# A change to a kernel

A Trainium2 kernel in raw Bass. Each change is traced through the code before it is run; then its result is given, and at the end why.

## The inputs

From the reference program:

~~~python
D_MODEL = 1024
BATCH = 1
SEQ = 1024
DEPTH = 1
DEC_BATCH = 1
DEC_SEQ = 256
PAST_LEN = 128
F32 = jnp.float32
HEAD_DIM = 64
MIX_WIDTH = D_MODEL
N_HEADS_A = MIX_WIDTH // (2 * HEAD_DIM)
WIDTH_A = N_HEADS_A * HEAD_DIM
N_HEADS_B = MIX_WIDTH // (2 * HEAD_DIM)
N_KV_B = N_HEADS_B // 4
WIDTH_B = N_HEADS_B * HEAD_DIM
KV_WIDTH_B = N_KV_B * HEAD_DIM
IN_COLS = 3 * WIDTH_A + WIDTH_B + 2 * KV_WIDTH_B
SPLITS = (WIDTH_A, 2 * WIDTH_A, 3 * WIDTH_A, 3 * WIDTH_A + WIDTH_B, 3 * WIDTH_A + WIDTH_B + KV_WIDTH_B)
DILATED_PATTERNS = ((128, 1), (512, 4), (2048, 16))
ROPE_THETA = 500000.0
ROPE_DIMS_A = HEAD_DIM // 4
AXIAL_THETA = 10000.0
GRID_W = 64
Q_BLOCK = 128
N_GROUPS = 4
EXPERTS_PER_GROUP = 8
N_EXPERTS = N_GROUPS * EXPERTS_PER_GROUP
TOP_K_IN_GROUP = 2
D_EXPERT = D_MODEL // 2
MOE_BLOCK = 128
EPS = 1e-6
NEG = -1e30
kernel_name = 'hybrid_dilated_axial_hmoe_encoder'
_drawn_inputs = setup_inputs
def setup_inputs(seed: int = 0) -> dict:
    key = jax.random.key(seed)
    ks = jax.random.split(key, 26)
    D = D_MODEL
    nrm = jax.random.normal
    return {
        'x_prompt': nrm(ks[0], (BATCH, SEQ, D), F32),
        'x_sample': nrm(ks[1], (DEC_BATCH, DEC_SEQ, D), F32),
        'c_prompt': nrm(ks[2], (BATCH, D), F32),
        'c_sample': nrm(ks[3], (DEC_BATCH, D), F32),
        'ln1_g': 1.0 + 0.05 * nrm(ks[4], (DEPTH, D), F32),
        'ln2_g': 1.0 + 0.05 * nrm(ks[5], (DEPTH, D), F32),
        'w_ada': 0.5 * D ** -0.5 * nrm(ks[6], (DEPTH, D, 6 * D), F32),
        'b_ada': 0.02 * nrm(ks[7], (DEPTH, 6 * D), F32),
        'w_in': D ** -0.5 * nrm(ks[8], (DEPTH, D, IN_COLS), F32),
        'w_out': MIX_WIDTH ** -0.5 * nrm(ks[9], (DEPTH, MIX_WIDTH, D), F32),
        'qn_g': 1.0 + 0.05 * nrm(ks[10], (DEPTH, HEAD_DIM), F32),
        'kn_g': 1.0 + 0.05 * nrm(ks[11], (DEPTH, HEAD_DIM), F32),
        'on_a_g': 1.0 + 0.05 * nrm(ks[12], (DEPTH, WIDTH_A), F32),
        'on_b_g': 1.0 + 0.05 * nrm(ks[13], (DEPTH, WIDTH_B), F32),
        'w_rg': D ** -0.5 * nrm(ks[14], (DEPTH, D, N_GROUPS), F32),
        'b_rg': 0.01 * nrm(ks[15], (DEPTH, N_GROUPS), F32),
        'w_re': D ** -0.5 * nrm(ks[16], (DEPTH, D, N_EXPERTS), F32),
        'b_re': 0.01 * nrm(ks[17], (DEPTH, N_EXPERTS), F32),
        'w1': D ** -0.5 * nrm(ks[18], (DEPTH, N_EXPERTS, D, D_EXPERT), F32),
        'w3': D ** -0.5 * nrm(ks[19], (DEPTH, N_EXPERTS, D, D_EXPERT), F32),
        'w2': D_EXPERT ** -0.5 * nrm(ks[20], (DEPTH, N_EXPERTS, D_EXPERT, D), F32),
        'lnf_g': 1.0 + 0.05 * nrm(ks[21], (D,), F32),
        'w_adaf': 0.5 * D ** -0.5 * nrm(ks[22], (D, 2 * D), F32),
        'b_adaf': 0.02 * nrm(ks[23], (2 * D,), F32),
    }
def setup_inputs(seed=0):
    import zlib
    import numpy as np
    out = dict(_drawn_inputs(seed))
    spreads = {}
    factors = {'ln1_g': 4.974,
     'ln2_g': 3.299,
     'qn_g': 8.0,
     'kn_g': 8.0,
     'on_a_g': 4.43,
     'on_b_g': 4.625,
     'b_rg': 37.895,
     'b_re': 8.0}
    for name, (base, spread) in spreads.items():
        noise = np.random.default_rng([zlib.crc32(name.encode()), seed]).standard_normal(out[name].shape)
        drawn = base * np.exp(spread * noise) if base else spread * noise
        out[name] = jnp.asarray(drawn.astype(out[name].dtype))
    for name, factor in factors.items():
        out[name] = (out[name] * factor).astype(out[name].dtype)
    return out
~~~

## The kernel

This version passes the check below. Parts that the changes do not touch are left out, as marked.

~~~python
from contextlib import ExitStack
import numpy as np
import concourse.bass as bass
from concourse import mybir
F32 = mybir.dt.float32
F32R = mybir.dt.float32r
BF16 = mybir.dt.bfloat16
I32 = mybir.dt.int32
ALU = mybir.AluOpType
ACT = mybir.ActivationFunctionType
AX = mybir.AxisListType
P = 128
D = 1024
KC = D // P
S0, S1 = 1024, 256
T = S0 + S1
NT = T // P
NT0 = S0 // P
HD = 64
NHA = NHB = 8
# ... lines 21 to 26 left out
HALF = 512
SCALE = HD ** -0.5
VW = HD + 1
BW = HD + 2
VA = NHA * VW
WIN = 256
NOV = (2 * T) // P - 1
NBLK = NE + NOV
NRAW, NEXTRA = 12, 8
BLOCKS = [(0, 512), (512, 1024), (1024, 1536), (1536, 2048), (2048, 2304)]
# ... lines 37 to 63 left out
    def sb(self, name, shape, dt=F32):
        return self.ctx.enter_context(self.nc.sbuf_tensor(f"{self.prefix}_{name}", shape, dt))
# ... lines 66 to 77 left out
def stage_modulation(nc, retired, w_hi, w_lo, cT, first, x_all, c_all, w_ada, b_ada, ln1_g, w_in, rope_tab, qn_g, kn_g, mods):
# ... lines 79 to 83 left out
    with ExitStack() as ctx:
        m = Memory(nc, ctx, "mod", retired)
        ring = m.sb("ring", [P, NR, WHALF])
        c_sb, norm_w, row = first.sh1[0:2, :], first.a1[0:2, :], first.x[0:2]
# ... lines 88 to 193 left out
def stage_projection(nc, retired, w_hi, w_lo, cT, first, x_all, mods, rope_tab, w_ada, b_ada, w_adaf, b_adaf, ln2_g, lnf_g, q_dram, k_dram, v_dram):
    CW, KS, NR = 256, 4, 2
    with ExitStack() as ctx:
# ... lines 197 to 208 left out
        tp = m.ps("tp", (P, D))
# ... lines 210 to 215 left out
        staged, stored = m.sems("staged", 5), m.sems("stored", 5)
        bank_read = copied[:3] + squared[3:]
        LAST = NT - 1
        PLACE = (slice(0, 512), slice(512, 1024), None, slice(1024, 1536), slice(1536, 1792))
# ... lines 220 to 224 left out
        row, norm_w = m.sb("row", [2, 2, CW]), m.sb("norm_w", [2, CW])
        pm = [m.ps(f"pm{i}", (P, HALF)) for i in range(2)]
        PLACES = [(t, n) for t in range(NT) for n in ((3, 4, 0, 1, 2) if t == LAST else (0, 1, 2, 3, 4))]
        PLACE_OF = {place: g for g, place in enumerate(PLACES)}
# ... lines 229 to 241 left out
        def _(sp):
# ... lines 243 to 254 left out
            def load_bias(i):
# ... lines 256 to 260 left out
                sp.dma_start(row[:, i % 2, :], b[cols].unsqueeze(0).to_broadcast([2, CW])).then_inc(bias_loaded[i % 2], 16)
# ... lines 262 to 265 left out
            def store_row(i):
# ... lines 267 to 271 left out
                sp.dma_start(mods[:, 2 + v, part * CW:(part + 1) * CW], row[:, i % 2, :]).then_inc(row_stored, 16)
# ... lines 273 to 276 left out
            def body(t, b, u, s_next, last):
# ... lines 278 to 281 left out
                if peeled and t == NT0 - 2:
                    sp.wait_ge(h_ready, NT0)
                    first.load_mods(sp, mods, 1)
                for n in order(last):
# ... lines 286 to 293 left out
                    if n == 4:
                        sp.wait_ge(staged[4], t + 2)
                        sp.dma_start(k_dram[bass.ts(t, P), WA:WA + 128], stage[:, 1536:1664]).then_inc(stored[4], 16)
                        sp.dma_start(v_dram[bass.ts(t, P), VA:VA + 128], stage[:, 1664:1792]).then_inc(stored[4], 16)
# ... lines 298 to 303 left out
                    rows = values[:].rearrange("p h d -> p (h d)") if n == 2 else stage[:, PLACE[n]]
                    sp.dma_start(dst[bass.ts(t, P), c:c + w], rows).then_inc(stored[n], 16)
# ... lines 306 to 308 left out
            for n in range(4):
                sp.wait_ge(stored[n], 16 * (NT + 1))
            sp.wait_ge(stored[4], 32 * (NT + 1))
# ... lines 312 to 335 left out
        def _(act):
            def square(t, b, u):
                act.wait_ge(x_loaded[b], (u + 1) * 16)
                if not isinstance(t, int) or t:
                    act.wait_ge(tp_ready, t)
                act.activation(h[:], x[:, b, :], ACT.Square, scale=D ** -0.5, accum_out=ss[:, b:b + 1]).then_inc(ss_ready, 1)
            def split_hi(t, b):
                act.wait_ge(tp_ready, t + 1)
                act.copy(hT_hi[:, b].rearrange("p k t -> p (k t)")[:, 0:HALF], tp[:, 0:HALF])
                act.copy(hT_hi[:, b].rearrange("p k t -> p (k t)")[:, HALF:D], tp[:, HALF:D]).then_inc(hi_ready, 1)
            square(0, 0, 0)
            split_hi(0, 0)
            def body(t, b, u, s_next, last):
                if not last:
                    square(t + 1, 1 - b, u + b)
                for n in order(last):
                    lo, hi = BLOCKS[n]
                    act.wait_ge(proj_ready[n], t + 1)
                    act.wait_ge(stored[n], (t + 1) * (16 if n < 4 else 32))
                    if n == 2:
                        act.copy(values[:, :, 0:HD], pp[PLACE_OF[t, n] % 4][:].rearrange("p (h d) -> p h d", d=HD)).then_inc(copied[n], 1)
                    else:
                        act.copy(stage[:, PLACE[n]], pp[PLACE_OF[t, n] % 4][:, 0:hi - lo]).then_inc(copied[n], 1)
                    if n >= 3:
                        w = (512, 128)[n - 3]
                        act.wait_ge(staged[7 - n], t + 1)
                        act.activation(sq[:, 0:w], pp[PLACE_OF[t, n] % 4][:, 0:w], ACT.Square, scale=HD ** -0.5).then_inc(squared[n], 1)
                    if n == 2 and not last:
                        split_hi(t + 1, 1 - b)
            for n in range(5):
                act.sem_inc(stored[n], 16 if n < 4 else 32)
# ... lines 367 to 369 left out
        def _(dve):
# ... lines 371 to 395 left out
            def norm_b(t, b, u, n, last):
# ... lines 397 to 414 left out
                for c in range(2):
                    step = dve.tensor_tensor(s5[:, :, :, c, :], v5[:, :, :, 1 - c, :],
# ... lines 417 to 449 left out
        def _(pe):
            def transposes(t):
# ... lines 452 to 456 left out
                mm.then_inc(tp_ready, 1)
# ... lines 458 to 472 left out
            def body(t, b, u, s_next, last):
                pe.wait_ge(hT_ready, t + 1)
                for n in order(last):
                    lo, hi = BLOCKS[n]
                    if PLACE_OF[t, n] >= 4:
                        t0, n0 = PLACES[PLACE_OF[t, n] - 4]
                        pe.wait_ge(bank_read[n0], t0 + 2)
                    for k in range(KC):
                        for a, w in ((hT_hi, w_hi), (hT_hi, w_lo), (hT_lo, w_hi)):
                            mm = pe.matmul(pp[PLACE_OF[t, n] % 4][:, 0:hi - lo], a[:, b, k, :], w[:, k, lo:hi],
# ... lines 483 to 503 left out
        for t in range(2):
            sp.dma_start(self.raw[:, KC + 2 + t, :], x_all[t * P:(t + 1) * P, :]).then_inc(self.x_loaded[t], 16)
    def load_o(self, sp, o_dram):
        for t in range(2):
            sp.dma_start(self.raw[:, KC + t, :], o_dram[t * P:(t + 1) * P, :]).then_inc(self.o_loaded[t], 16)
def stage_dilated(nc, retired, ahead, kT_b, kL_b, v2_b, parts_b, qT_b, ident_f, ident, fold, q_dram, k_dram, v_dram, count_tab, branches, y_dram):
# ... lines 510 to 516 stand in the diff
    with ExitStack() as ctx:
        m = Memory(nc, ctx, "dil", retired)
        flat = ahead.raw[:].rearrange("p s d -> p (s d)")
        sizes = (NT * 2 * P, NT * 2 * P, 7 * WIN, WIN, (NT0 + 1) * VA)
        q, k, counts, zeros, v_near = (flat[:, sum(sizes[:i]):sum(sizes[:i + 1])] for i in range(len(sizes)))
        q, k = (z.rearrange("p (t n) -> p t n", n=2 * P) for z in (q, k))
        counts, v_near = counts.rearrange("p (n w) -> p n w", w=WIN), v_near.rearrange("p (t h d) -> p t h d", h=NHA, d=VW)
        far_k, far_l = m.sb("far_k", [P, 2, 4, WIN], F32R), m.sb("far_l", [P, 2, 4, WIN], F32R)
        parts_k = m.sb("parts_k", [P, 2, NT, 4, HD], F32R)
        parts_q = m.sb("parts_q", [P, 2, NT, 2, HD], F32R)
        qT, kT, kL = m.sb("qT", [P, 2, T], F32R), m.sb("kT", [P, 2, KW], F32R), m.sb("kL", [P, 2, KW], F32R)
        v_far, v_sam = m.sb("v_far", [P, NT0, NHA, VW]), m.sb("v_sam", [P, 2, NHA, VW])
        s, prob, pT = m.sb("s", [P, 2, 2, WIN]), m.sb("prob", [P, 2, 2, WIN]), m.sb("pT", [P, 2, 4, P])
        ob = m.sb("ob", [P, 2, STEPS, 2, BW])
        warm = m.sb("warm", [P, 1])
        sc = [m.ps(f"sc{i}") for i in range(2)]
        tp = [m.ps(f"tp{i}") for i in range(2)]
        op = [m.ps(f"op{i}") for i in range(2)]
        gp = [m.ps(f"gp{i}") for i in range(2)]
        names = ("id_made", "id_ready", "zeros_made", "pads_made", "zeros_stored", "counts_loaded", "v_loaded", "kv_loaded",
                 "qb_loaded", "k_hi", "q_hi", "k_lo", "q_lo", "b_hi", "b_lo", "turned", "turn_kept", "scores_ready", "masked",
                 "exped", "tp_ready", "pT_kept", "pv_ready", "o_kept")
        (id_made, id_ready, zeros_made, pads_made, zeros_stored, counts_loaded, v_loaded, kv_loaded, qb_loaded, k_hi, q_hi,
         k_lo, q_lo, b_hi, b_lo, turned, turn_kept, scores_ready, masked, exped, tp_ready, pT_kept, pv_ready, o_kept
# ... lines 541 to 546 stand in the diff
                   (1, "low", 4), (None, "k", NT0), (None, "low", NT0)]
        def far_copy(h, i):
            what, t0, w = turns(i)
            dst = (far_k, far_l)[what][:, h % 2, :, t0 * P // 4:(t0 + w) * P // 4]
            return dst, gp[(NGR * h + i) % 2][:, 0:w * P].rearrange("p (m c) -> p c m", c=4)
        def turns_at(i):
            return range((3 * i + 1) // 2, (3 * i + 4) // 2) if i < 6 else ()
        def turns_b_at(i):
            return range(i, i + 1) if i < 7 else range(2 * i - 7, 2 * i - 5)
        @block.sync
        def _(sp):
            def load_heads(hp):
                cols, at = slice(hp * P, (hp + 1) * P), slice(hp % 2 * P, (hp % 2 + 1) * P)
                if hp >= 2:
                    sp.wait_ge(k_lo, 2 * hp - 2)
                    sp.wait_ge(q_lo, 2 * hp - 2)
# ... lines 563 to 565 left out
            sp.dma_start(counts.rearrange("p n w -> p (n w)"), count_tab).then_inc(counts_loaded, 16)
# ... lines 567 to 569 left out
            sp.dma_start(v_near[:, 1:NT0].rearrange("p t h d -> p t (h d)"), va[64:S0 - 64, :].rearrange("(t p) n -> p t n", p=P)
                         ).then_inc(v_loaded, 16)
            sp.dma_start(v_near[0:64, NT0].rearrange("p h d -> p (h d)"), va[S0 - 64:S0, :]).then_inc(v_loaded, 16)
# ... lines 573 to 575 left out
            sp.dma_start(v_sam[:].rearrange("p t h d -> p t (h d)"), va[S0:T, :].rearrange("(t p) n -> p t n", p=P)
                         ).then_inc(v_loaded, 16)
            load_heads(1)
            for h in range(NHA):
# ... lines 580 to 584 left out
                    sp.dma_start(k[:, :, 0:P], k_dram[:, WA:WA + P].rearrange("(t p) n -> p t n", p=P)).then_inc(kv_loaded, 16)
                    sp.wait_ge(q_lo, 6)
                    sp.dma_start(q[:, :, 0:P], v_dram[:, VA:VA + P].rearrange("(t p) n -> p t n", p=P)).then_inc(kv_loaded, 16)
                if h == 6:
                    sp.wait_ge(q_lo, 8)
                    sp.dma_start(q[:, 0:4, P:2 * P], q_dram[0:P, WA:2 * WA].rearrange("p (t n) -> p t n", n=P)).then_inc(qb_loaded, 16)
                for g in range(2):
# ... lines 592 to 598 stand in the diff
                        sp.wait_ge(zeros_made, 1)
                    first, end = NE + (h - 1) * NOV // (NHA - 2), NE + h * NOV // (NHA - 2)
# ... lines 601 to 607 stand in the diff
            make_identity(nc, pool, ident_f, id_made)
            pool.memset(v_near[:, 0], 0.0).then_inc(pads_made, 1)
            pool.memset(v_near[:, NT0], 0.0).then_inc(pads_made, 1)
            pool.memset(zeros[:], 0.0).then_inc(zeros_made, 1)
            for h in range(NHA):
                cols = slice(h % 4 * HD, (h % 4 + 1) * HD)
                pool.wait_ge(k_hi, h + 1)
# ... lines 615 to 628 left out
            for kv in range(NKVB):
                step = pool.tensor_tensor(v2_b[:, :, kv, 1, :], q[:, :, kv * HD:(kv + 1) * HD], v2_b[:, :, kv, 0, :].bitcast(F32),
                                          ALU.subtract)
            step.then_inc(b_lo, 1)
        @block.scalar
        def _(act):
            def split_hi(h):
                cols = slice(h % 4 * HD, (h % 4 + 1) * HD)
# ... lines 637 to 639 left out
                for c in range(2):
                    step = act.copy(parts_k[:, h % 2, :, c, :], k[:, :, cols])
                step.then_inc(k_hi, 1)
                act.wait_ge(q_loaded[h // 2], 16)
                act.copy(parts_q[:, h % 2, :, 0, :], q[:, :, cols]).then_inc(q_hi, 1)
            def split_hi_b(kv):
                act.wait_ge(kv_loaded, 32)
                act.wait_ge(turned, NGR * (NHA - 1 + kv))
                for c in range(2):
                    step = act.copy(parts_k[:, kv, :, c, :], k[:, :, kv * HD:(kv + 1) * HD])
                step.then_inc(b_hi, 1)
                if kv == 0:
                    act.wait_ge(qb_loaded, 16)
                    act.copy(parts_b[:, :, 0, :].rearrange("p (t a) d -> p t a d", a=2), q[:, 0:4, P:2 * P].rearrange("p t (a d) -> p t a d", d=HD)).then_inc(b_hi, 1)
                    return
                for i in range(NKVB):
                    step = act.copy(v2_b[:, :, i, 0, :], q[:, :, i * HD:(i + 1) * HD])
                step.then_inc(b_hi, 1)
            def keep_turned(h, i):
                n = NGR * h + i
                what, t0, w = turns(i)
# ... lines 661 to 666 stand in the diff
                c = SAMPLE if t0 == NT0 else PAD + t0 * P
                if t0 < NT0:
                    act.copy(*far_copy(h, i))
                if what == 0:
                    act.copy(kT[:, h % 2, c:c + w * P], gp[n % 2][:, 0:w * P]).then_inc(turn_kept, 1)
                else:
                    act.copy(kL[:, h % 2, c:c + w * P], gp[n % 2][:, 0:w * P]).then_inc(turn_kept, 1)
            def keep_turned_b(i):
                n = NGR * NHA + i
                kv, what, t0 = TURNS_B[i]
                act.wait_ge(turned, n + 1)
                if what == "q":
                    act.copy(qT_b[:].rearrange("p h t -> p (h t)"), gp[n % 2][:]).then_inc(turn_kept, 1)
                    return
                dst = kT_b if what == "k" else kL_b
                if kv is None:
                    act.copy(dst[:, :, S0:T], gp[n % 2][:].rearrange("p (k t) -> p k t", k=NKVB)).then_inc(turn_kept, 1)
                else:
                    act.copy(dst[:, kv, t0 * P:(t0 + 4) * P], gp[n % 2][:]).then_inc(turn_kept, 1)
            def exp(n):
                h, i = divmod(n, STEPS)
                act.wait_ge(masked, n + 1)
                if n >= 2:
                    act.wait_ge(tp_ready, n - 1)
                for x in range(2):
                    step = act.activation(prob[:, n % 2, x, :], s[:, n % 2, x, :], ACT.Exp, bias=ob[:, h % 2, i, x, HD + 1:BW], scale=-1.0)
                step.then_inc(exped, 1)
            act.wait_ge(zeros_made, 1)
            act.activation(warm[:], zeros[:, 0:1], ACT.Exp)
            split_hi(0)
            act.wait_ge(pads_made, 5)
            for i in range(NGR):
                keep_turned(0, i)
            split_hi(1)
            exp(0)
            for n in range(LAST):
                h, i = divmod(n, STEPS)
                if n + 1 < LAST:
                    exp(n + 1)
                if h + 1 < NHA:
# ... lines 707 to 713 left out
                if i == 4:
                    if h + 2 < NHA:
                        split_hi(h + 2)
                    elif h + 2 == NHA:
                        split_hi_b(0)
        @block.vector
        def _(dve):
            dve.wait_ge(id_made, 2)
            dve.tensor_copy(ident[:], ident_f[:]).then_inc(id_ready, 1)
            dve.tensor_tensor(fold[:], ident_f[:, 0:HD], ident_f[:, HD:P], ALU.add).then_inc(id_ready, 1)
            dve.memset(parts_k[:, :, :, 3, :].bitcast(F32), 0.0).then_inc(pads_made, 1)
            for z in (kT, kL):
                dve.memset(z[:, :, 0:PAD].bitcast(F32), 0.0)
                dve.memset(z[:, :, PAD + S0:SAMPLE].bitcast(F32), 0.0).then_inc(pads_made, 1)
            def mask(n):
                h, i = divmod(n, STEPS)
# ... lines 730 to 736 stand in the diff
                for x in range(2):
                    if i == NT0:
                        table = 5 + x
                    elif x == 0:
                        table = 0 if i == 0 else 2 if i == NT0 - 1 else 1
                    else:
                        table = 3 + i // 4
                    step = dve.tensor_tensor_reduce(s[:, n % 2, x, :], sc[n % 2][:, x * WIN:(x + 1) * WIN], counts[:, table, :], -SCALE, 3e38,
                                                    ALU.add, ALU.min, ob[:, h % 2, i, x, HD + 1:BW])
                step.then_inc(masked, 1)
            def keep_pT(n):
                dve.wait_ge(tp_ready, n + 1)
                if n >= 2:
                    dve.wait_ge(pv_ready, n - 1)
                dve.tensor_copy(pT[:, n % 2].rearrange("p c t -> p (c t)"), tp[n % 2][:]).then_inc(pT_kept, 1)
            def keep_o(g):
                h, j = divmod(g, 3)
                dve.wait_ge(pv_ready, 3 * (g + 1))
                dve.tensor_copy(ob[:, h % 2, 3 * j:3 * j + 3, :, 0:VW],
# ... lines 756 to 766 left out
        def _(pe):
            def turn(h, i):
                n = NGR * h + i
                what, t0, w = turns(i)
                pe.wait_ge(q_lo if what == 2 else k_lo if what else k_hi, h + 1)
                if n >= 2:
                    pe.wait_ge(turn_kept, n - 1)
                for t in range(w):
                    if what == 2:
                        src = parts_q[:, h % 2, t0 + t].rearrange("p a d -> p (a d)")
                    elif what == 0:
                        src = parts_k[:, h % 2, t0 + t, 0:2].rearrange("p a d -> p (a d)")
                    else:
                        src = parts_k[:, h % 2, t0 + t, 2:4].rearrange("p a d -> p (a d)")
                    mm = pe.transpose(gp[n % 2][:, t * P:(t + 1) * P].bitcast(F32R), src, ident[:])
                mm.then_inc(turned, 1)
            def turn_b(i):
                n = NGR * NHA + i
                kv, what, t0 = TURNS_B[i]
                pe.wait_ge(b_lo, 2 if what == "q" else 1 if kv == 0 else 3)
                pe.wait_ge(turn_kept, n - 1)
                for j in range(4):
                    of, t = (j // 2, NT0 + j % 2) if kv is None else (kv, t0 + j)
                    if what == "q":
                        src = parts_b[:, j].rearrange("p a d -> p (a d)")
                    elif what == "k":
# ... lines 793 to 795 left out
                    mm = pe.transpose(gp[n % 2][:, j * P:(j + 1) * P].bitcast(F32R), src, ident[:])
                mm.then_inc(turned, 1)
            def scores(n):
                h, i = divmod(n, STEPS)
                b = h % 2
                if i == 0:
                    pe.wait_ge(turn_kept, NGR * (h + 1))
                if n >= 2:
                    pe.wait_ge(masked, n - 1)
                for x in range(2):
# ... lines 806 to 821 stand in the diff
                if n >= 2:
                    pe.wait_ge(pT_kept, n - 1)
                for j in range(4):
                    mm = pe.transpose(tp[n % 2][:, j * P:(j + 1) * P], prob[:, n % 2, j // 2, (j % 2) * P:(j % 2 + 1) * P], ident_f[:])
                mm.then_inc(tp_ready, 1)
            def values(n):
                h, i = divmod(n, STEPS)
                g = n // 3
                pe.wait_ge(pT_kept, n + 1)
                if n == 0:
                    pe.wait_ge(v_loaded, 16 * 6)
                if n % 3 == 0 and g >= 2:
                    pe.wait_ge(o_kept, g - 1)
                for x in range(2):
                    c = (2 * (n % 3) + x) * VW
                    for j in range(2):
                        if i == NT0:
# ... lines 839 to 843 left out
                        mm = pe.matmul(op[g % 2][:, c:c + VW], pT[:, n % 2, 2 * x + j, :], v, start=(j == 0), stop=(j == 1))
# ... lines 845 to 851 left out
            for n in range(LAST):
                h, i = divmod(n, STEPS)
# ... lines 854 to 856 left out
                if h + 1 < NHA:
# ... lines 858 to 865 left out
def stage_grouped(nc, retired, ahead, w_out, on_a_g, on_b_g, x_all, kT, kL, v2, parts0, qT0, ident_f, ident, fold, q_dram, branches, o_dram):
    near_dram, far_dram = branches
    G = NHB // NKVB
    TILES = (0, 1, 2, NT0, 3, 4, NT0 + 1, 5, 6, 7)
    MAIN = [tile < NT0 for tile in TILES]
    UNITS = [(t, kv) for t in range(NT) for kv in range(NKVB)]
    STEPS = [(u, hh) for u, (t, _) in enumerate(UNITS) for hh in (range(G) if MAIN[t] else (None,))]
    LAST, NU = len(STEPS), len(UNITS)
    FIRST_OF = {u: min(n for n, (w, _) in enumerate(STEPS) if w == u) for u in range(NU)}
    END_OF = {u: max(n for n, (w, _) in enumerate(STEPS) if w == u) + 1 for u in range(NU)}
# ... lines 876 to 881 left out
    with ExitStack() as ctx:
        m = Memory(nc, ctx, "gqa", retired)
        q = m.sb("q", [P, 2, WA])
        parts, qT = (parts0, m.sb("parts", [P, NHB, 2, HD], F32R)), (qT0, m.sb("qT", [P, G, P], F32R))
        s, prob = m.sb("s", [P, 2, S0]), m.sb("prob", [P, 2, S0])
# ... lines 887 to 890 left out
        near, far = m.sb("near", [P, 2, NHA, BW]), m.sb("far", [P, 2, NHA, BW])
# ... lines 892 to 895 left out
        sc = [m.ps(f"sc{i}", (P, S0)) for i in range(2)]
        tp = [m.ps(f"tp{i}") for i in range(2)]
        ot, gp = m.ps("ot"), m.ps("gp")
# ... lines 899 to 902 left out
        tp_ready, hi_kept, lo_kept = m.sems("tp_ready", 2), m.sems("hi_kept", 2), m.sems("lo_kept", 2)
        q_loaded, stored, joined, parts_loaded = (m.sems("q_loaded", 2), m.sems("stored", 2), m.sems("joined", 2),
# ... lines 905 to 921 left out
        def _(sp):
            def load_q(t):
                sp.dma_start(q[:, t % 2, :], q_dram[TILES[t] * P:(TILES[t] + 1) * P, WA:2 * WA]).then_inc(q_loaded[t % 2], 16)
            def load_branches(t):
                rows = slice(TILES[t] * P, (TILES[t] + 1) * P)
                sp.dma_start(near[:, t % 2], near_dram[rows]).then_inc(parts_loaded[t % 2], 16)
                if MAIN[t]:
                    sp.dma_start(far[:, t % 2], far_dram[rows]).then_inc(parts_loaded[t % 2], 16)
# ... lines 930 to 933 left out
            for t in range(NT):
                if t == 4:
                    for b in range(2):
                        sp.wait_ge(joined[b], 16)
                        sp.wait_ge(stored[b], 16)
# ... lines 939 to 949 left out
                sp.dma_start(o_dram[TILES[t] * P:(TILES[t] + 1) * P, WA:2 * WA], o[:, t % 2, 1, :]).then_inc(stored[t % 2], 16)
            for b in range(2):
                sp.wait_ge(stored[b], 16 * (NT // 2))
                sp.wait_ge(joined[b], 16 * (NT // 2))
        @block.gpsimd
        def _(pool):
# ... lines 956 to 965 left out
            def join(t):
# ... lines 967 to 972 left out
                pool.tensor_tensor(near[:, b, :, 0:VW], near[:, b, :, 0:VW], far[:, b, :, 0:VW], ALU.add).then_inc(summed, 1)
            def divide(t):
# ... lines 975 to 978 left out
                pool.tensor_tensor(o[:, b, 0, :].rearrange("p (h d) -> p h d", d=HD), near[:, b, :, 0:HD],
                                   rsum[:].unsqueeze(2).to_broadcast([P, NHA, HD]), ALU.mult).then_inc(merged, 1)
# ... lines 981 to 1000 left out
        def _(act):
            def exp(n):
                u, hh = STEPS[n]
                act.wait_ge(masked, n + 1)
                if n >= 2:
                    act.wait_ge(tp_ready[1], n - 1)
                if hh is not None:
                    act.activation(prob[:, n % 2, :], s[:, n % 2, :], ACT.Exp, bias=neg_max[:, u % 2, hh:hh + 1], scale=-1.0,
                                   accum_out=den[:, u % 4, hh:hh + 1]).then_inc(exped, 1)
                    return
                for j in range(G):
                    c = slice(j * S1, (j + 1) * S1)
                    step = act.activation(prob[:, n % 2, c], s[:, n % 2, c], ACT.Exp, bias=neg_max[:, u % 2, j:j + 1], scale=-1.0,
                                          accum_out=den[:, u % 4, j:j + 1])
                step.then_inc(exped, 1)
            def keep_hi(n):
                u, hh = STEPS[n]
                for half in range(2):
                    act.wait_ge(tp_ready[half], n + 1)
                    if hh in (0, None) and u >= 2 and half == 0:
                        act.wait_ge(pv_ready, u - 1)
                    act.copy(*halves(p_hi, u, hh, half)).then_inc(hi_kept[half], 1)
            def keep_q(n):
                for kind, u in shared_at(n):
                    if kind != "fold":
                        act.wait_ge(used, TURN[kind, u] + 1)
                        act.copy(qT[u % 2][:].rearrange("p h t -> p (h t)"), gp[:]).then_inc(qT_kept, 1)
            def weigh(t):
# ... lines 1029 to 1031 left out
                act.activation(weight[:], gap[:], ACT.Exp).then_inc(weighted, 1)
            def keep_oT(u):
# ... lines 1034 to 1036 left out
                act.copy(oT[:, u % 2].rearrange("p h t -> p (h t)"), ot[:]).then_inc(oT_kept, 1)
# ... lines 1038 to 1051 left out
        def _(dve):
            dve.wait_ge(consts, 2)
            def mask(n):
                u, hh = STEPS[n]
                dve.wait_ge(scores_ready, n + 1)
                if n >= 2:
                    dve.wait_ge(exped, n - 1)
                for j in (range(G) if hh is None else (hh,)):
                    c = slice(j * S1, (j + 1) * S1) if hh is None else slice(0, S0)
                    w = S1 if hh is None else S0
                    step = dve.tensor_tensor_reduce(s[:, n % 2, c], sc[n % 2][:, c], zero[:].to_broadcast([P, w]), -SCALE, 3e38,
                                                    ALU.add, ALU.min, neg_max[:, u % 2, j:j + 1])
                step.then_inc(masked, 1)
            def keep_lo(n):
                u, hh = STEPS[n]
                for half in range(2):
                    dve.wait_ge(hi_kept[half], n + 1)
                    lo, src = halves(p_lo, u, hh, half)
                    hi, _ = halves(p_hi, u, hh, half)
                    dve.tensor_tensor(lo, src, hi.bitcast(F32), ALU.subtract).then_inc(lo_kept[half], 1)
            def rden_of(u):
                if u >= 2:
                    dve.wait_ge(o_ready, u - 1)
                dve.wait_ge(exped, END_OF[u])
                dve.reciprocal(rden[:, u % 2, :], den[:, u % 4, :]).then_inc(rden_ready, 1)
            def take_o(u):
# ... lines 1078 to 1080 left out
                if t >= 2:
                    dve.wait_ge(stored[t % 2], 16 * (t // 2))
# ... lines 1083 to 1085 left out
            def gaps(t):
# ... lines 1087 to 1090 left out
                dve.tensor_tensor(low[:], near[:, b, :, HD + 1], far[:, b, :, HD + 1], ALU.min).then_inc(lowest, 1)
# ... lines 1092 to 1094 left out
            def sums(t):
# ... lines 1096 to 1102 left out
                dve.reciprocal(rsum[:], near[:, b, :, HD]).then_inc(rsum_ready, 1)
# ... lines 1104 to 1143 left out
        def _(pe):
            def scores(n):
# ... lines 1146 to 1161 left out
                mm.then_inc(scores_ready, 1)
            def p_transposes(n):
                pe.wait_ge(exped, n + 1)
                c = NT0 // 2
                for half in range(2):
# ... lines 1167 to 1170 left out
                    mm.then_inc(tp_ready[half], 1)
            def values(u, part, of):
# ... lines 1173 to 1179 left out
                lo, hi = part * n_ch // of, (part + 1) * n_ch // of
# ... lines 1181 to 1224 left out
def stage_output(nc, retired, ahead, w1, w3, logits, o_dram, x_all, mods, w_rg, b_rg, w_re, b_re,
                 x1, h2_dram):
    NL = NG + NE
    with ExitStack() as ctx:
# ... lines 1229 to 1240 left out
        tp, tp2 = m.ps("tp", (P, D)), m.ps("tp2", (P, D))
# ... lines 1242 to 1305 left out
        def _(act):
# ... lines 1307 to 1313 left out
            def split_hi(t, b):
                act.wait_ge(tp_ready, t + 1)
                for c in (0, HALF):
                    step = act.copy(oT_hi[:, b].rearrange("p k t -> p (k t)")[:, c:c + HALF], tp[:, c:c + HALF])
                step.then_inc(oT_hi_ready, 1)
            def keep_h2T(t):
                act.wait_ge(tp2_ready, t + 1)
                for c in (0, HALF):
                    step = act.copy(h2T[:].rearrange("p k t -> p (k t)")[:, c:c + HALF], tp2[:, c:c + HALF])
# ... lines 1323 to 1429 left out
def stage_route(nc, retired, extra, extra_loaded, xg, x_loaded, h2_dram, w2, w3, logits, gates, slots, tokens, overflow):
# ... lines 1431 to 1433 left out
    with ExitStack() as ctx:
# ... lines 1435 to 1443 left out
        rows = m.sb("rows", [P, 2], I32)
# ... lines 1445 to 1455 left out
        before = m.sb("before", [P, NT + 1, NE], BF16)
# ... lines 1457 to 1463 left out
        tp = m.ps("tp")
        own_sem, consts, subbed, exped, d_ready, e_ready, sel_ready, pos_ready, places_ready, tokens_ready, tokens_kept, rows_ready, blk_ready = (
# ... lines 1466 to 1492 left out
        def _(sp):
            for n in range(NEXTRA):
                w, k = (w2[0], FE // P) if n < NEXTRA // 2 else (w3[1], KC)
                rows = slice(n, n + 1) if n < NEXTRA // 2 else slice(2 * n - NEXTRA, 2 * n - NEXTRA + 2)
# ... lines 1497 to 1505 left out
        def _(dve):
# ... lines 1507 to 1535 left out
            for t in range(NT):
                step = dve.tensor_tensor(before[:, t + 1, :], before[:, t, :], sel[:, t, :], ALU.add)
# ... lines 1538 to 1603 left out
def stage_experts(nc, retired, xg, x_loaded, ident, raw, raw_loaded, extra, extra_loaded, tokens, overflow, h2_dram, w1, w3, w2, y_dram):
    FC = FE // P
    CH, NSPL = D, 6
    with ExitStack() as ctx:
        m = Memory(nc, ctx, "exp", retired)
        w_hi, w_lo = m.sb("w_hi", [P, NSPL, CH], F32R), m.sb("w_lo", [P, NSPL, CH], F32R)
        rows = m.sb("rows", [P, 2], I32)
# ... lines 1611 to 1615 left out
        py, txp = m.ps("py", (P, D)), m.ps("txp", (P, D))
# ... lines 1617 to 1731 left out
        def _(act):
# ... lines 1733 to 1744 left out
            def split_hT(e):
                act.wait_ge(th_ready, e + 1)
                act.copy(hT_hi[:].rearrange("p k t -> p (k t)"), thp[:]).then_inc(hT_hi_ready, 1)
# ... lines 1748 to 1752 left out
            def keep_y(e):
                act.wait_ge(used, number(e + 1, 7) + 1)
                act.wait_ge(y_stored, 16 * (e + 1))
                act.copy(y[:], py[:]).then_inc(y_kept, 1)
# ... lines 1757 to 1782 left out
            def over(j):
# ... lines 1784 to 1786 left out
                act.copy(y[:], py[:]).then_inc(o_y_kept, 1)
# ... lines 1788 to 1917 left out
def stage_combine(nc, retired, raw, ident, gates, slots, x1, y_dram, mods, out):
    NY, NM, AHEAD = 3, 3, 4
    with ExitStack() as ctx:
# ... lines 1921 to 1930 left out
        stored, g2_loaded, last_loaded = m.sems("stored", 2), m.sems("g2_loaded", 2), m.sems("last_loaded", 2)
# ... lines 1932 to 1939 left out
        def _(sp):
            def store(t):
                sp.wait_ge(res_ready, t + 1)
                sp.dma_start(out[t * P:(t + 1) * P, :], res[:, t % 2, :]).then_inc(stored[t % 2], 16)
# ... lines 1944 to 1948 left out
            for b in range(2):
                sp.wait_ge(stored[b], 16 * (NT // 2))
# ... lines 1951 to 1971 left out
        def _(act):
            for t in range(NT):
                for i in range(2):
                    step = act.activation(gate[:, t, i, :], ident[:], ACT.Copy, scale=gates[:, i, t:t + 1])
                step.then_inc(gate_ready, 1)
# ... lines 1977 to 1988 left out
        def _(dve):
# ... lines 1990 to 2001 left out
            for t in range(NT):
# ... lines 2003 to 2007 left out
                if t >= 2:
                    dve.wait_ge(stored[t % 2], t // 2 * 16)
# ... lines 2010 to 2025 left out
def hybrid_encoder_kernel(nc, x_all, c_all, ln1_g, ln2_g, w_ada, b_ada, w_in, w_out, qn_g, kn_g, on_a_g, on_b_g,
# ... lines 2027 to 2044 left out
    with ExitStack() as ctx:
        m = Memory(nc, ctx, "kv", retired)
        kT, kL, v2 = m.sb("kT", [P, NKVB, T], F32R), m.sb("kL", [P, NKVB, T], F32R), m.sb("v2", [P, NT, NKVB, 2, HD], F32R)
        partsB, qTB = m.sb("parts", [P, NHB, 2, HD], F32R), m.sb("qT", [P, NHB // NKVB, P], F32R)
        ident_f, ident, fold = ahead.ident, m.sb("ident", [P, P], F32R), m.sb("fold", [P, HD])
        stage_dilated(nc, retired, ahead, kT, kL, v2, partsB, qTB, ident_f, ident, fold, q, k, v, count_tab, branches, y)
        stage_grouped(nc, retired, ahead, w_out, on_a_g, on_b_g, x_all, kT, kL, v2, partsB, qTB, ident_f, ident, fold, q, branches, o)
# ... lines 2052 to 2070 left out
def rope_table():
# ... lines 2072 to 2076 left out
    for S in (S0, S1):
        pos = np.arange(S)
        c, s = angles(pos, HD // 4, 500000.0)
        cr, sr = angles(pos // 64, HD // 2, 10000.0)
        cc, sc = angles(pos % 64, HD // 2, 10000.0)
        parts.append(np.concatenate([c, c, -s, s, cr, cr, cc, cc, -sr, sr, -sc, sc], axis=1))
    return np.concatenate(parts).astype(np.float32)
def count_table():
    def counted(delta, patterns, valid=True):
        times = sum(((delta % dil == 0) & (np.abs(delta) <= reach)).astype(np.float64) for dil, reach in patterns) * valid
# ... lines 2087 to 2093 stand in the diff
_LAYER = ("ln1_g", "ln2_g", "w_ada", "b_ada", "w_in", "w_out", "qn_g", "kn_g", "on_a_g", "on_b_g", "w_rg", "b_rg", "w_re",
          "b_re", "w1", "w3", "w2")
_FINAL = ("lnf_g", "w_adaf", "b_adaf")
def kernel(**inputs):
    import concourse.bacc as _bacc
    from concourse.bass_utils import run_bass_kernel_spmd as _run
    arrays = {
# ... lines 2101 to 2115 left out
    return y[None, :S0], y[None, S0:]
~~~

## The check

Each version is built for the chip and then run in the instruction-level simulator with its race detector on. The run must end, and the outputs must be finite and agree with the reference within bounds. A version can fail by a data race, a semaphore race, a deadlock, NaN or inf, wrong values, a read of memory that it has not written, or a refusal by the build. The simulator fills memory that was never written with NaN and refuses most reads of bytes that still belong to an earlier tile.

## Change 1, to the kernel above

~~~diff
--- before.py
+++ after.py
@@ -510,7 +510,7 @@
     near_dram, far_dram = branches
     HP, STEPS = NHA // 2, NT0 + 1
     LAST = NHA * STEPS
-    PAD = 64
+    PAD, STORES = 64, 16 * 7
     KW = PAD + S0 + PAD + S1
     SAMPLE = PAD + S0 + PAD
     NGR = STEPS
@@ -541,6 +541,8 @@
          ) = (m.sem(n) for n in names)
         q_loaded, k_loaded, stored = m.sems("q_loaded", HP), m.sems("k_loaded", HP), m.sems("stored", 2)
         block = m.block()
+        def by_class(b):
+            return qT[:, b, 0:S0].rearrange("p (c m) -> p c m", c=4)
         def turns(i):
             return i // 3, 4 * (i % 3), min(4, NT - 4 * (i % 3))
         TURNS_B = [(0, "k", 0), (0, "k", 4), (0, "low", 0), (0, "low", 4), (0, "q", 0), (1, "k", 0), (1, "k", 4), (1, "low", 0),
@@ -592,7 +594,9 @@
                     sp.wait_ge(o_kept, 3 * h + 2 + g)
                     sp.dma_start(far_dram[g * 512:(g + 1) * 512, h, :].rearrange("(p c) d -> p c d", c=4),
                                  ob[:, b, 4 * g:4 * g + 4, 1, :]).then_inc(stored[b], 16)
-                sp.dma_start(near_dram[0:S0, h, :].rearrange("(t p) d -> p t d", p=P), ob[:, b, 0:NT0, 0, :]).then_inc(stored[b], 16)
+                for c in range(4):
+                    sp.dma_start(near_dram[0:S0, h, :].rearrange("(t m c) d -> c m t d", m=P // 4, c=4)[c],
+                                 ob[c * P // 4:(c + 1) * P // 4, b, 0:NT0, 0, :]).then_inc(stored[b], 16)
                 sp.dma_start(near_dram[S0:T, h, :].rearrange("(t p) d -> p t d", p=P), ob[:, b, NT0, :, :]).then_inc(stored[b], 16)
                 if 1 <= h < NHA - 1:
                     if h == 1:
@@ -601,7 +605,7 @@
                     sp.dma_start(y_dram[first * P:end * P, :].rearrange("(p b) (r d) -> p (b r) d", p=P, d=WIN),
                                  zeros[:].unsqueeze(1).to_broadcast([P, (end - first) * D // WIN, WIN])).then_inc(zeros_stored, 16)
             for b in range(2):
-                sp.wait_ge(stored[b], 64 * (NHA // 2))
+                sp.wait_ge(stored[b], STORES * (NHA // 2))
             sp.wait_ge(zeros_stored, 16 * (NHA - 2))
         @block.gpsimd
         def _(pool):
@@ -661,6 +665,10 @@
                 act.wait_ge(turned, n + 1)
                 if i == 0 and h >= 2:
                     act.wait_ge(scores_ready, STEPS * (h - 1))
+                if what == 2 and t0 < NT0:
+                    act.copy(by_class(h % 2)[:, :, t0 * P // 4:(t0 + w) * P // 4],
+                             gp[n % 2][:, 0:w * P].rearrange("p (m c) -> p c m", c=4)).then_inc(turn_kept, 1)
+                    return
                 if what == 2:
                     act.copy(qT[:, h % 2, t0 * P:(t0 + w) * P], gp[n % 2][:, 0:w * P]).then_inc(turn_kept, 1)
                     return
@@ -730,7 +738,7 @@
                 if n == 0:
                     dve.wait_ge(counts_loaded, 16)
                 if i == 0 and h >= 2:
-                    dve.wait_ge(stored[h % 2], 64 * (h // 2))
+                    dve.wait_ge(stored[h % 2], STORES * (h // 2))
                 dve.wait_ge(scores_ready, n + 1)
                 if n >= 2:
                     dve.wait_ge(exped, n - 1)
@@ -806,16 +814,16 @@
                     near_keys = slice(SAMPLE, SAMPLE + WIN) if i == NT0 else slice(i * P, i * P + WIN)
                     hi, lo = kT[:, b, near_keys], kL[:, b, near_keys]
                     if i == NT0:
-                        rows = slice(S0 + x * P, S0 + (x + 1) * P)
+                        rows = qT[:, b, S0 + x * P:S0 + (x + 1) * P]
                     elif x == 0:
-                        rows = slice(i * P, (i + 1) * P)
+                        rows = by_class(b)[:, :, i * P // 4:(i + 1) * P // 4]
                     else:
                         g, c = divmod(i, 4)
-                        rows = slice(g * 512 + c, (g + 1) * 512, 4)
+                        rows = by_class(b)[:, c, g * P:(g + 1) * P]
                         hi, lo = far_k[:, b, c, :], far_l[:, b, c, :]
                     out = sc[n % 2][:, x * WIN:(x + 1) * WIN]
-                    pe.matmul(out, qT[:, b, rows], hi, start=True, stop=False)
-                    mm = pe.matmul(out, qT[:, b, rows], lo, start=False, stop=True)
+                    pe.matmul(out, rows, hi, start=True, stop=False)
+                    mm = pe.matmul(out, rows, lo, start=False, stop=True)
                 mm.then_inc(scores_ready, 1)
             def p_transposes(n):
                 pe.wait_ge(exped, n + 1)
@@ -2087,7 +2095,8 @@
         return np.where(times > 0, np.log(np.maximum(times, 1)) / SCALE, -1e30)
     key, row = np.arange(WIN)[None, :], np.arange(P)[:, None]
     near, far, every = [(1, 64)], [(1, 64), (4, 256)], [(1, 64), (4, 256), (16, 1024)]
-    tables = [counted(key - 64 - row, near, ok) for ok in (key >= 64, key >= 0, key < WIN - 64)]
+    mixed_row = 4 * (row % 32) + row // 32
+    tables = [counted(key - 64 - mixed_row, near, ok) for ok in (key >= 64, key >= 0, key < WIN - 64)]
     tables += [counted(key - P * g - row, far) for g in range(2)]
     tables += [counted(key - P * g - row, every) for g in range(2)]
     return np.concatenate(tables, axis=1).astype(np.float32)
~~~

### Trace

1. The hunks, in order.
- `PAD, STORES = 64, 16 * 7` adds a constant.
- `by_class(b)` gives a `[P, 4, 256]` view of `qT[:, b, 0:S0]`.
- The near store of each head becomes four DMAs from 32-partition slices of `ob`, each incrementing `stored[b]`.
- The final wait on `stored[b]` uses `STORES * (NHA // 2)`.
- `keep_turned` gets a branch for query turns of main tokens: PSUM bank `gp[n % 2]` to `qT`, incrementing `turn_kept`.
- `mask` waits for `STORES * (h // 2)`.
- `scores` takes its stationary operand from `by_class` for main tokens.
- `count_table` permutes the rows of tables 0, 1 and 2 with `mixed_row`.

2. Constant and view. `KW`, `SAMPLE` and `NGR` still use `PAD` = 64. `qT` is `[P, 2, 1280]`, and `qT[:, b, 0:1024]` split as `(c m)` with c=4 gives m=256: class c sits at columns 256c to 256c+255. The view stays below column 1024, so the sample queries at 1024 to 1279 are not in it. No new buffer is added.

3. Query writes. `turns(i)` gives what=2 for i=6, 7, 8 with t0=0, 4, 8 and w=4, 4, 2.
- i=6: destination columns m 0:128 of each class, shape `[P, 4, 128]`. The source `gp[n % 2][:, 0:512]` as `p (m c) -> p c m` is `[P, 4, 128]`. Local token 4m+c goes to class c, place m.
- i=7: destination m 128:256, holding tokens 512 + 4m' + c, which is place 128+m'. Correct.
- i=8: t0=8 equals `NT0`, so the new branch is not taken and the old copy writes columns 1024:1280.

Together they write all 1280 columns. Each path increments `turn_kept` once and then returns, so the count of 9 per head holds. The PSUM source has a step of 4 fp32 elements, which ScalarE may read at any multiple of its element size; the destination is SBUF F32R, as in the old copy. Only one bank is read.

4. Can a `qT` write overtake a reader of the old head? The write for head h uses slot h%2, last read by head h-2, whose steps end at 9(h-1). `act.wait_ge(scores_ready, STEPS * (h - 1))` at i=0 covers that: for h=2 it waits for 9, for h=7 for 54. The later i=6 copy is on the same ScalarE queue after that wait. For the readers, `pe.wait_ge(turn_kept, NGR * (h + 1))` requires all nine turns. Since the whole slot is gated both ways, changing the order of columns inside it opens nothing.

5. Score operands.
- Near, x=0, i=0: `by_class(b)[:, :, 0:32]`, shape `[P, 4, 32]`. Flat column 32c+m is token 4m+c.
- i=3: m 96:128, token 384+4m'+c. i=7: m 224:256, token 896 to 1023.
- Far, i=5: g=1, c=1, m 128:256, token 512+4r+1. The old slice `512+1 : 1024 : 4` gave the same tokens in the same order, so the far key tables 3 and 4 need no permutation.
- i=8: the natural sample slices, both x.

`far_k` and `far_l` selection is unchanged.

6. Is `[P, 4, 32]` legal as a stationary operand? Strides are 256 and 1, so it cannot be folded to one dimension. Dim 0 still steps one partition, and the Trainium skill's SBUF page describes an operand as a start address with step and count pairs in a 4-D layout, so the pattern fits the encoding; step 256 fits 16 bits. There are 128 columns, matching the 128 output partitions. Whether the builder's own matmul check counts the product of free dims is not shown by the printed lines. This stays a small residual risk; the later dims never leave the `qT` row.

7. Masks. Output partition r = 32c+m should stand for local token 4m+c. `mixed_row = 4 * (row % 32) + row // 32` gives exactly that: row 0 is 0, row 31 is 124, row 32 is 1, row 127 is 127. `mask` uses tables 0, 1, 2 only for x=0 with i<8. The sample step uses 5+x and far uses 3+i//4; both keep `row`. The shape is still `[128, 1]` against `[1, 256]`, so the table layout stays seven windows. The `ok` conditions depend on the key alone. Key place j at step i is token 128i+j-64, so delta is j-64-token, matching.

8. Downstream of the scores. The row maximum goes to `ob[:, h % 2, i, x, HD + 1:BW]`, per partition; `exp` reads it per partition. The transposes put keys on partitions and rows in columns; `values` returns rows to partitions in the same order. `keep_o` copies the PSUM rows to `ob` without mixing partitions. So `ob[32c+m, b, i, 0, :]` holds token 128i+4m+c throughout, numerator, sum and maximum alike.

9. Near store. `"(t m c) d -> c m t d"` with m=32, c=4 infers t=8, and `[c]` leaves `[32, 8, 66]`, element (m, t) at token 128t+4m+c. The source `ob[32c:32c+32, b, 0:8, 0, :]` is `[32, 8, 66]` with BW=66. They match. Partition is dim 0 alone on the SBUF side; the last dim is contiguous on both. The four DMAs write disjoint tokens and cover 0 to 1023. The far store `(p c)` with i=4g+c is still right, and the sample store is unchanged. Row order in `near_dram` is therefore natural, as `load_branches` expects.

10. Store timing. The near DMAs are issued after `sp.wait_ge(o_kept, 3 * h + 3)` from g=1, which is all three groups of the head, nine steps. Every slot 0 to 8 has landed in `ob`. The maximum columns were written by `mask`, which precedes exp, transpose and value matmul through waits, so they are ordered as well.

11. Semaphore counts. Per head: 2 far, 4 near, 1 sample = 7 DMAs, 112, which is `STORES`. At h=2 `mask` waits for `stored[0]` >= 112; at h=7 for `stored[1]` >= 336; at the end 448. Could increments of a later head fill the earlier count? Head 2's stores need `o_kept` >= 8, which follows from steps of head 2 that the mask wait gates. So only the seven DMAs of head 0 can be in that count, and the full sum means each has landed. Both printed waits on this stage's `stored` were changed; unseen lines are not judged.

12. Deadlock. SP issues the four DMAs without any new wait, so the cycle mask, PE, `keep_o`, SP, mask keeps its shape. The local name `c` in the SP loop is not read afterwards in the printed lines.

13. Weighing. The permutation is consistent across `qT`, the near tables and the store, the far order is preserved, and the counts agree. The riskiest new access is the near stationary operand `by_class(b)[:, :, i * P // 4:(i + 1) * P // 4]`; its ordering is closed by `pe.wait_ge(turn_kept, NGR * (h + 1))`, and its meaning by `mixed_row`. What remains is a builder refusal of the two-level pattern, which seems unlikely. The forecast is a pass.

Verdict before the run: it passes the check (chance of passing: 88 in 100).

### Result

The version was refused by the build.

~~~text
AssertionError: matmul: the stationary operand (lhsT) lowers to [[2560, 128], [256, 4], [1, 32]], which must be a [K, M] pattern with exactly one free dimension (got 3 dims including the partition dim); slice or rearrange lhsT so its free dims merge (the compiler back end: "RHS AP can only have one free dimension")
  line 2058, in hybrid_encoder_kernel: stage_dilated(nc, retired, ahead, kT, kL, v2, partsB, qTB, ident_f, ident, fold, q, k, v, count_tab, branches, y)
  line 774, in stage_dilated: @block.tensor
  line 858, in _: scores(0)
  line 825, in scores: pe.matmul(out, rows, hi, start=True, stop=False)
~~~

## Trying a fix

The message gives the first near operand's pattern: 128 partitions, then [256, 4] and [1, 32], two free dims where the builder takes one. It comes from `by_class(b)[:, :, i * P // 4:(i + 1) * P // 4]`, which the change introduced: class step 256, 32 columns each. Step 6 noticed the two levels but left the builder's rule as a small risk. The far operand is contiguous and fits. One repair is a class order in which both reads are single progressions. Within each 512-token group, order columns as class, m, tile: position 128c + 4m + t. A far class is then 128 adjacent columns, and a near tile has step 4. Near rows stay 32c + m; far rows become 4m + t, so the far tables and stores must follow. This needs no second query buffer.

~~~diff
--- before.py
+++ after.py
@@ -511,5 +511,5 @@
     HP, STEPS = NHA // 2, NT0 + 1
     LAST = NHA * STEPS
-    PAD, STORES = 64, 16 * 7
+    PAD, STORES = 64, 16 * 13
     KW = PAD + S0 + PAD + S1
     SAMPLE = PAD + S0 + PAD
@@ -543,5 +543,5 @@
         block = m.block()
         def by_class(b):
-            return qT[:, b, 0:S0].rearrange("p (c m) -> p c m", c=4)
+            return qT[:, b, 0:S0].rearrange("p (n r) -> p n r", r=P)
         def turns(i):
             return i // 3, 4 * (i % 3), min(4, NT - 4 * (i % 3))
@@ -593,6 +593,7 @@
                 for g in range(2):
                     sp.wait_ge(o_kept, 3 * h + 2 + g)
-                    sp.dma_start(far_dram[g * 512:(g + 1) * 512, h, :].rearrange("(p c) d -> p c d", c=4),
-                                 ob[:, b, 4 * g:4 * g + 4, 1, :]).then_inc(stored[b], 16)
+                    for t in range(4):
+                        sp.dma_start(far_dram[g * 512 + t * P:g * 512 + (t + 1) * P, h, :].rearrange("(m c) d -> m c d", c=4),
+                                     ob[t:P:4, b, 4 * g:4 * g + 4, 1, :]).then_inc(stored[b], 16)
                 for c in range(4):
                     sp.dma_start(near_dram[0:S0, h, :].rearrange("(t m c) d -> c m t d", m=P // 4, c=4)[c],
@@ -667,6 +668,8 @@
                     act.wait_ge(scores_ready, STEPS * (h - 1))
                 if what == 2 and t0 < NT0:
-                    act.copy(by_class(h % 2)[:, :, t0 * P // 4:(t0 + w) * P // 4],
-                             gp[n % 2][:, 0:w * P].rearrange("p (m c) -> p c m", c=4)).then_inc(turn_kept, 1)
+                    for c in range(4):
+                        step = act.copy(by_class(h % 2)[:, t0 + c, :].rearrange("p (m t) -> p m t", t=4),
+                                        gp[n % 2][:, 0:w * P].rearrange("p (t m c) -> p c m t", t=4, c=4)[:, c])
+                    step.then_inc(turn_kept, 1)
                     return
                 if what == 2:
@@ -817,8 +820,9 @@
                         rows = qT[:, b, S0 + x * P:S0 + (x + 1) * P]
                     elif x == 0:
-                        rows = by_class(b)[:, :, i * P // 4:(i + 1) * P // 4]
+                        g, t = divmod(i, 4)
+                        rows = qT[:, b, g * 512 + t:(g + 1) * 512:4]
                     else:
-                        g, c = divmod(i, 4)
-                        rows = by_class(b)[:, c, g * P:(g + 1) * P]
+                        c = i % 4
+                        rows = by_class(b)[:, i, :]
                         hi, lo = far_k[:, b, c, :], far_l[:, b, c, :]
                     out = sc[n % 2][:, x * WIN:(x + 1) * WIN]
@@ -2098,5 +2102,6 @@
     mixed_row = 4 * (row % 32) + row // 32
     tables = [counted(key - 64 - mixed_row, near, ok) for ok in (key >= 64, key >= 0, key < WIN - 64)]
-    tables += [counted(key - P * g - row, far) for g in range(2)]
+    far_row = 32 * (row % 4) + row // 4
+    tables += [counted(key - P * g - far_row, far) for g in range(2)]
     tables += [counted(key - P * g - row, every) for g in range(2)]
     return np.concatenate(tables, axis=1).astype(np.float32)
~~~

Every score operand now has one free dim: step 4 for near, as the old far slice had, and step 1 for far. Near masks and stores keep their order; the two far tables and far stores follow rows 4m + t. Each head makes 8 + 4 + 1 = 13 stores, matching `STORES`. No tile is added. The main new risk is the far DMA source, which steps four partitions in dim 0; the builder may refuse it. A pass is more likely than not. Chance of passing: 77 in 100.

The patched version passed the check.

The run confirms that the builder takes both score operands, and also the far store's source `ob[t:P:4, b, 4 * g:4 * g + 4, 1, :]`, the risk that the forecast named; the patched version was not run on a chip. The patch cures the fault for the check. It keeps the class-ordered `qT` and contiguous far reads, but gives up one run per class over all 1024 tokens, natural far row order, and two far stores per head, now eight.

## Why change 1 failed

The message supplies the deciding rule: lhsT must have "exactly one free dimension". In a plain matmul (no `perf_mode`), as here, several free dims of more than one element are allowed only where they merge, which needs the outer step to equal the inner step times the inner count.

Before the change, `qT` held the main tokens in natural order. A near tile was then a unit-step slice and a far class was a slice with step 4, so both were single progressions.

On a chip. The build refuses this version, so no program exists and nothing reaches a chip.

The trace in hindsight. Step 6 reached the right place and closed it wrongly. It noted that the strides 256 and 1 "cannot be folded to one dimension", then wrote "so the pattern fits the encoding", taking the SBUF page's general 4-D operand layout as permission for a matmul's stationary operand. What the encoding has room for is not what the builder accepts as lhsT. Step 6 called the builder's check a small risk, and step 13 wrote that a refusal "seems unlikely"; neither had a line behind it.

The printed code gave a warning: every stationary slice in the old `scores` has one free dim, while the new near slice is the first printed there with two that do not merge.

Step 2 has a slip that changes nothing: it says that `NGR` uses `PAD`, but `NGR = STEPS`, which is 9; of the three names, only `KW` and `SAMPLE` use `PAD`. Steps 4 and 11, on which the ordering and the counts rest, hold when recounted.

To carry over. When a change rearranges the columns that a matmul reads as its stationary operand, write out the lowered step and count pairs and check that the free dims merge into one; fitting the general operand encoding is not enough.
